# A change to a kernel

A Trainium2 kernel in raw Bass. Each change is traced through the code before it is run; then its result is given, and at the end why.

## The inputs

From the reference program:

~~~python
D_MODEL = 2048
BATCH = 1
SEQ = 512
DEPTH = 1
DEC_BATCH = 8
DEC_SEQ = 8
PAST_LEN = 2048
PAGE_SIZE = 128
ATT_HEADS = 16
ATT_HEAD_DIM = 64
D_ATT = ATT_HEADS * ATT_HEAD_DIM
Q_BLOCK = 128
D_SSM = D_MODEL
SSM_HEAD_DIM = 64
SSM_HEADS = D_SSM // SSM_HEAD_DIM
SSM_GROUPS = 8
SSM_STATE = 128
CONV_WIDTH = 4
CONV_DIM = D_SSM + 2 * SSM_GROUPS * SSM_STATE
SSD_CHUNK = 128
PEER_HEADS = 8
N_KEYS = 128
N_EXPERTS = N_KEYS * N_KEYS
PK_DIM = 256
PK_HALF = PK_DIM // 2
PK_TOPK = 16
PEER_BLOCK = 128
IN_SIZES = (D_ATT, D_ATT, D_ATT, ATT_HEADS, D_SSM, CONV_DIM, SSM_HEADS, D_MODEL, D_MODEL)
N_IN = 3 * D_ATT + ATT_HEADS + D_SSM + CONV_DIM + SSM_HEADS + 2 * D_MODEL
DEEPNORM_ALPHA = (2 * DEPTH) ** 0.25
DEEPNORM_BETA = (8 * DEPTH) ** -0.25
NORM_EPS = 1e-5
CACHE_FORGET_BIAS = 7.0
kernel_name = 'fox_mamba2_peer_hybrid_step'
~~~

The reference program's inputs, by name, type and shape:

~~~text
x_prompt: float32 [1, 512, 2048]
x_sample: float32 [8, 8, 2048]
cache_k: float32 [1, 160, 128, 16, 64]
cache_v: float32 [1, 160, 128, 16, 64]
cache_logf: float32 [1, 160, 128, 16]
state_ssm: float32 [1, 8, 32, 64, 128]
state_conv: float32 [1, 8, 3, 4096]
page_table: int32 [8, 16]
w_in: float32 [1, 2048, 13360]
b_fgate: float32 [1, 16]
conv_w: float32 [1, 4, 4096]
conv_b: float32 [1, 4096]
dt_bias: float32 [1, 32]
a_log: float32 [1, 32]
d_skip: float32 [1, 32]
ssm_norm_w: float32 [1, 2048]
w_br_att: float32 [1, 1024, 2048]
w_br_ssm: float32 [1, 2048, 2048]
w_out: float32 [1, 2048, 2048]
ln1_g: float32 [1, 2048]
ln1_b: float32 [1, 2048]
w_query: float32 [1, 2048, 2048]
sub_keys: float32 [1, 8, 2, 128, 128]
expert_u: float32 [1, 16384, 2048]
expert_v: float32 [1, 16384, 2048]
ln2_g: float32 [1, 2048]
ln2_b: float32 [1, 2048]
~~~

## The kernel

This version passes the check below. Parts that the changes do not touch are left out, as marked.

~~~python
from contextlib import ExitStack
import concourse.bass as bass
from concourse import mybir
F32 = mybir.dt.float32
F32R = mybir.dt.float32r
I32 = mybir.dt.int32
U32 = mybir.dt.uint32
ALU = mybir.AluOpType
ACT = mybir.ActivationFunctionType
AX = mybir.AxisListType.X
ds = bass.ds
P = 128
D = 2048
KT = D // P
TP, NB, TB = 512, 8, 8
TS = NB * TB
# ... lines 17 to 20 left out
SH, SG, SR, SN = 32, 8, 4, 128
PAGES, PAGE = 16, 128
PH, NK, TOPK = 8, 128, 16
PICKS = PH * TOPK
# ... lines 25 to 31 left out
class Tools:
# ... lines 33 to 35 left out
    def pool_sem(self, name):
        return self.whole.enter_context(self.nc.semaphore(name))
    def sem(self, name):
        self.sems.append(self.ctx.enter_context(self.nc.semaphore(name)))
        return self.sems[-1]
# ... lines 41 to 55 left out
    def hold(self, eng, name):
        if name not in self.held:
            self.held[name] = self.sem("held_" + name)
        eng.sem_inc(self.held[name], 1)
# ... lines 60 to 62 left out
def project_and_prompt(nc, tl, io, dr):
# ... lines 64 to 77 left out
    tile_of = lambda r, t: X0 + 8 * r + CONV.index(t) if t in CONV else Z0 + 12 * r + PLAIN.index(t)
    with ExitStack() as ctx:
        sb = lambda n, s, d=F32: ctx.enter_context(nc.sbuf_tensor(n, s, d))
# ... lines 81 to 87 left out
        acc = ctx.enter_context(nc.psum_tensor("a_acc", [P, 8, 512], F32))
# ... lines 89 to 97 left out
        flight = tl.pool_sem("a_flight")
# ... lines 99 to 101 left out
        v_stored = tl.pool_sem("a_v_stored")
# ... lines 103 to 141 left out
        x_flight = tl.pool_sem("f_flight")
# ... lines 143 to 157 left out
        o_flight = tl.pool_sem("d_flight")
# ... lines 159 to 169 left out
        with nc.Block() as block:
            @block.sync
            def _(sp):
# ... lines 173 to 201 left out
                def body(r, t):
# ... lines 203 to 206 left out
                    if t in CONV:
                        c = CONV.index(t)
# ... lines 209 to 302 left out
            def _(act):
# ... lines 304 to 361 left out
                def exps(r, s):
# ... lines 363 to 366 left out
                    nc.scalar.activation(pr[:, s % 2, 0:n], p_s[:, s % 2, 0:n], ACT.Exp, bias=sm[:, s % 2, 1:2], accum_out=sm[:, s % 2, 2:3]
# ... lines 368 to 379 left out
                def body(r, t, last=False):
# ... lines 381 to 392 left out
                    if t - 1 in CONV:
                        silu(r, CONV.index(t - 1))
# ... lines 395 to 426 left out
            def _(dve):
# ... lines 428 to 517 left out
                def conv(r, t):
                    c = CONV.index(t)
# ... lines 520 to 543 left out
                def body(r, t, last=False):
                    s = step_of(t)
                    first = type(r) is int and r == 0
                    if s is not None and not (first and s == 0):
# ... lines 548 to 553 left out
                    if s is not None and not (first and s == 0):
                        normalize(*back(r, s, 1))
                    if t % 5 == 2 and not (first and t == 2):
# ... lines 557 to 590 left out
            def _(pool):
                def store(tau, r=0):
# ... lines 593 to 597 left out
                    if late and tau - FIRST in CONV:
                        pool.wait_ge(conv_sum, 8 * r + CONV.index(tau - FIRST) + 1)
                        pool.sem_inc(stored[tau % RING], 16)
                        return
                    if late:
                        tl.hold(pool, "a_pool")
                        pool.dma_start(dr["uT"][ds(tile_of(r, tau - FIRST), 1)].rearrange("a p n -> (a p) n"), out[:, tau % RING, :]).then_inc(flight, 16)
                        pool.wait_ge(flight, 16 * 12 * r + 16 * (FIRST + 8 + PLAIN.index(tau - FIRST) + 1))
# ... lines 606 to 610 left out
                    pool.sem_inc(stored[tau % RING], 16)
                def store_head(h, k):
# ... lines 613 to 616 left out
                    pool.sem_inc(o_stored, 1)
                def store_conv(r, c):
# ... lines 619 to 624 left out
                    pool.sem_inc(x_stored, 1)
                def body(r, t):
                    if t - 1 in CONV:
                        store_conv(r, CONV.index(t - 1))
# ... lines 629 to 642 left out
def mamba_and_samples(nc, tl, io, dr):
# ... lines 644 to 650 left out
    with ExitStack() as ctx:
        sb = lambda n, s, d=F32: ctx.enter_context(nc.sbuf_tensor(n, s, d))
# ... lines 653 to 738 left out
        lf_in = tl.pool_sem("e_lf_in")
        k_in = [tl.pool_sem(f"e_k_in{s}") for s in range(RK)]
        v_in = [tl.pool_sem(f"e_v_in{s}") for s in range(RV)]
# ... lines 742 to 760 left out
        with nc.Block() as block:
            @block.sync
            def _(sp):
# ... lines 764 to 771 left out
                def load_sums(g):
                    for i in range(SR):
                        row = dr["cs"][SR * g + i:SR * g + i + 1, :]
                        sp.dma_start(csb[:, g % 2, i, :], row.to_broadcast([P, T])).then_inc(loaded[g % 2], 16)
# ... lines 776 to 827 left out
            def _(pool):
# ... lines 829 to 832 left out
                def page_k(b, c):
# ... lines 834 to 836 left out
                    pool.indirect_dma_start(kr[:, n % RK, :], None, io["cache_k"],
                                            bass.IndirectOffsetOnAxis(ik[:, n:n + 1], axis=0)).then_inc(k_in[n % RK], 16)
                def page_v(b, c):
# ... lines 840 to 842 left out
                    pool.indirect_dma_start(vr[:, n % RV, :], None, io["cache_v"],
                                            bass.IndirectOffsetOnAxis(ik[:, n:n + 1], axis=0)).then_inc(v_in[n % RV], 16)
                def forgets(c):
                    pool.indirect_dma_start(lf[:, c * PAGE:(c + 1) * PAGE], None, io["cache_f"],
                                            bass.IndirectOffsetOnAxis(il[:, c:c + 1], axis=0)).then_inc(lf_in, 16)
# ... lines 848 to 1046 left out
            def _(act):
# ... lines 1048 to 1065 left out
                for g in range(8):
# ... lines 1067 to 1069 left out
                    for u in range(4):
                        nc.scalar.activation(pr[:, u, :], e_ps[:, u, :], ACT.Exp, bias=st[:, 4:5], accum_out=st[:, 5 + u:6 + u]).then_inc(e_out, 1)
                    nc.scalar.activation(prn[:, :], sn[:, :], ACT.Exp, bias=st[:, 4:5], accum_out=st[:, 9:10]).then_inc(e_out, 1)
# ... lines 1073 to 1236 left out
def front(nc, tl, io, dr):
# ... lines 1238 to 1246 left out
    with ExitStack() as ctx:
        place = lambda c, n, s, d=F32: c.enter_context(nc.sbuf_tensor(n, s, d))
        sb = lambda n, s: place(ctx, n, s)
        def over(*named):
            with ExitStack() as c:
                return [place(c, *one) for one in named]
# ... lines 1253 to 1255 left out
        xal = place(ctx, "f_xal", [P, KA, T], F32R)
        xah = place(ctx, "f_xah", [P, KA, T], F32R)
# ... lines 1258 to 1261 left out
        xsl = place(ctx, "f_xsl", [P, KT, T], F32R)
        xsh = place(ctx, "f_xsh", [P, KT, T], F32R)
# ... lines 1264 to 1266 left out
        mixL = place(ctx, "f_mixL", [P, KT, T], F32R)
        w, = over(("f_w", [P, RW, W]))
        wl = place(ctx, "f_wl", [P, RW, W], F32R)
        wh = place(ctx, "f_wh", [P, 2, W], F32R)
# ... lines 1271 to 1274 left out
        acc = ctx.enter_context(nc.psum_tensor("f_acc", [P, 8, 512], F32))
        junk = (x1T[:, :, 2 * P:3 * P], junkB)
# ... lines 1277 to 1292 left out
        tok_in = [tl.pool_sem(f"f_tok_in{j}") for j in range(5)]
# ... lines 1294 to 1307 left out
        q_stored = [tl.pool_sem(f"f_q_stored{k}") for k in range(4)]
        tok_stored = tl.pool_sem("f_tok_stored")
        turned_stored = [tl.pool_sem(f"f_turned_stored{j}") for j in range(5)]
# ... lines 1311 to 1318 left out
        with nc.Block() as block:
# ... lines 1320 to 1447 left out
            def _(act):
# ... lines 1449 to 1466 left out
                def square(j):
# ... lines 1468 to 1471 left out
                    nc.scalar.activation(junk[j >= 2][0:n, :, :], rr[0:n, j, :].rearrange("p (k c) -> p k c", c=P), ACT.Square,
                                         bias=st[0:n, j, 5:6], accum_out=st[0:n, j, 6:7]).then_inc(squares, 1)
# ... lines 1474 to 1544 left out
            def _(dve):
# ... lines 1546 to 1576 left out
                def add_residual(g, c, i, item):
# ... lines 1578 to 1585 left out
                    v.scalar_tensor_tensor(part, part, ALPHA, acc[0:n, out_bank(g, c, i), :], ALU.mult, ALU.add,
                                           accum_out=st[0:n, j, c:c + 1]).then_inc(summed, 1)
# ... lines 1588 to 1671 left out
            def _(pool):
# ... lines 1673 to 1678 left out
                    n = rows_of(j)
                    pool.wait_ge(copied, 4 * j + 4)
                    pool.dma_start(dr["x1T"][:, :, j * P:j * P + n].rearrange("k p n -> p k n"), x1T[:, :, j * P:j * P + n]
                                   ).then_inc(turned_stored[j], 16)
                def store_query(m):
                    lo, hi = COLS[m // NTL]
                    pool.wait_ge(q_out, m + 1)
                    pool.dma_start(dr["qT"][m % NTL, :, lo:hi], qo[:, m % 4, 0:hi - lo]).then_inc(q_stored[m % 4], 16)
                pool.wait_ge(item_done, O1)
                for j in range(5):
                    n = rows_of(j)
                    pool.dma_start(rr[0:n, j, :], io["x_tok"][j * P:j * P + n, :]).then_inc(tok_in[j], 16)
                for j in range(2):
                    store_tile(j)
                for j in range(2):
                    store_turned(j)
                for m in range(NTL):
                    store_query(m)
                    if m in (5, 7, 8):
                        store_tile((2, 3, 4)[(5, 7, 8).index(m)])
                    if m in (9, 11, 13):
                        store_turned((2, 3, 4)[(9, 11, 13).index(m)])
                for m in range(NTL, 2 * NTL):
                    store_query(m)
                pool.wait_ge(tok_stored, 80)
                for j in range(5):
                    pool.wait_ge(turned_stored[j], 16)
                for k in range(4):
                    pool.wait_ge(q_stored[k], 16 * 8)
def peer(nc, tl, io, dr):
    S = 2 * PH
    R = 8
    UN = 16
    ORDER = (0, 4, 1, 2, 3)
# ... lines 1713 to 1718 stand in the diff
    NG = NK * NK // (2 * P)
# ... lines 1720 to 1729 stand in the diff
            with ExitStack() as c:
                return [c.enter_context(nc.sbuf_tensor(n, sh, d)) for n, sh, d in named]
        qt = sb("i_qt", [P, S, P])
        sk, s1 = over(("i_sk", [P, S, NK], F32), ("i_s1", [P, S, NK], F32))
        hb = sb("i_hb", [P, 2, 2, NV])
        wb = sb("i_wb", [P, 2, 2, NV])
        gh = sb("i_gh", [P, 2, 2, NV], F32R)
        gl = sb("i_gl", [P, 2, 2, NV], F32R)
        tv, ti, tf, bv, bi, ba, bf, ex, ef = over(
            ("i_tv", [P, S, TOPK], F32), ("i_ti", [P, S, TOPK], U32), ("i_tf", [P, S, TOPK], F32), ("i_bv", [P, PH, TOPK], F32),
            ("i_bi", [P, PH, TOPK], U32), ("i_ba", [P, PH, TOPK], U32), ("i_bf", [P, 2, PH, TOPK], F32), ("i_ex", [P, 2, PICKS], F32),
            ("i_ef", [P, PICKS], F32))
        sum3 = sb("i_sum3", [P, D])
# ... lines 1743 to 1750 stand in the diff
        xT, ho = over(("i_xT", [P, KT, ND], F32), ("i_ho", [P, 4, ND], F32))
        vh = sb("i_vh", [P, 2, D], F32R)
        vl = sb("i_vl", [P, 2, D], F32R)
        ut = sb("i_ut", [P, RU, KT * P])
        gb = ut[:, RU - 2:RU, :]
        row = sb("i_row", [P, R, D])
        x1 = sb("i_x1", [P, 2, D])
        junk = sb("i_junk", [P, 512])
        st = sb("i_st", [P, 5, 10])
        ps = ctx.enter_context(nc.psum_tensor("i_ps", [P, 8, 512], F32))
        p_s, p_h = ps[:, 0:2, :], ps[:, 2:4, :]
        acc = ps[:, 4:8, :].rearrange("p a n -> p (a n)")
        rest = {0: x1[:, 0, :], 4: x1[:, 1, :], 3: x1[:, 0, :], 1: x1[:, 1, :], 2: qt.rearrange("p a b -> p (a b)")}
        sums = {0: acc, 4: acc, 3: sum3[:, :], 1: ps[:, 0:4, :].rearrange("p a n -> p (a n)"), 2: acc}
        const_in = tl.sem("i_const_in")
        gb_in = tl.sem("i_gb_in")
        q_in = tl.sem("i_q_in")
        scored = tl.sem("i_scored")
        s_copied = tl.sem("i_s_copied")
        routed = tl.sem("i_routed")
        best = tl.sem("i_best")
        gate_e = tl.sem("i_gate_e")
        gates_out = tl.sem("i_gates_out")
        x1_in = [tl.sem(f"i_x1_in{k}") for k in range(2)]
        q_first = [tl.sem(f"i_q_first{k}") for k in range(2)]
        xT_in = [tl.sem(f"i_xT_in{k}") for k in range(4)]
        ut_in = [tl.sem(f"i_ut_in{k}") for k in range(RU)]
        e_done = tl.sem("i_e_done")
        h_out = tl.sem("i_h_out")
# ... lines 1780 to 1786 stand in the diff
        moved = tl.pool_sem("i_moved")
        hi_out = tl.sem("i_hi_out")
        hi_in = tl.sem("i_hi_in")
        joined = tl.sem("i_joined")
        hw_in = [tl.sem(f"i_hw_in{k}") for k in range(2)]
        act_g = tl.sem("i_act_g")
        mul_out = tl.sem("i_mul_out")
        gh_out = tl.sem("i_gh_out")
        gl_out = tl.sem("i_gl_out")
        v_in = [tl.sem(f"i_v_in{k}") for k in range(RV)]
        vh_out = tl.sem("i_vh_out")
        vl_out = tl.sem("i_vl_out")
        v_done = tl.sem("i_v_done")
        tile_done = tl.sem("i_tile_done")
        x1_last = tl.sem("i_x1_last")
        mean_out = tl.sem("i_mean_out")
        squares = tl.sem("i_squares")
        var_out = tl.sem("i_var_out")
        root_out = tl.sem("i_root_out")
        normed = tl.sem("i_normed")
        y_out = tl.sem("i_y_out")
        rows_of = lambda j: TT[j][1]
        place = {j: p for p, j in enumerate(ORDER)}
        done = {j: p for p, j in enumerate(FIN)}
        first_v = {0: P + HP, 4: 2 * P + HP, LATE: 3 * P}
        h_flat = dr["Ha"].rearrange("g p r n -> (g p r n)").unsqueeze(1)
        w_flat = dr["Wd"].rearrange("g p r n -> (g p r n)").unsqueeze(1)
        v_rows = io["expert_v"].rearrange("(g p r) d -> g r p d", p=P, r=2)
        adds_by = lambda e: 0 if e < 6 else min(PICKS, (e - 5) * 9 // 8)
        gelu_at = [5] + [4 + 16 * u * 8 // 9 for u in range(1, 8)]
        with nc.Block() as block:
            @block.sync
            def _(sp):
                for half in range(2):
                    ks = slice(8 * half, 8 * half + 8)
                    sp.dma_start(qt[:, ks, :], dr["qT"][ks, :, 0:P].rearrange("k p n -> p k n")).then_inc(q_first[half], 16)
                    sp.dma_start(sk[:, ks, :], io["keysT"][:, ks, :]).then_inc(q_first[half], 16)
                for e in range(2):
                    sp.dma_start(ut[:, e, :], io["u_tiles"][e].rearrange("p k n -> p (k n)")).then_inc(ut_in[e], 16)
                    if e == 0:
                        for q in range(4):
                            ks = slice(4 * q, 4 * q + 4)
                            sp.dma_start(xT[:, ks, :], dr["x1T"][ks, :, P:4 * P].rearrange("k p n -> p k n")).then_inc(xT_in[q], 16)
                sp.dma_start(iota[:, :], io["iota16"]).then_inc(const_in, 16)
                sp.dma_start(tcol[:, :], io["tcol"]).then_inc(const_in, 16)
                sp.dma_start(x1[:, 0, :], dr["x1"][0:P, :]).then_inc(x1_in[0], 16)
                for e in range(2, RU):
                    sp.dma_start(ut[:, e, :], io["u_tiles"][e].rearrange("p k n -> p (k n)")).then_inc(ut_in[e], 16)
                def keys(p):
                    j, n = ORDER[p], rows_of(ORDER[p])
                    sp.wait_ge(scored, 2 * p)
                    sp.dma_start(qt[:, :, 0:n], dr["qT"][:, :, j * P:j * P + n].rearrange("k p n -> p k n")).then_inc(q_in, 16)
                def gate_tiles(n):
                    if n >= 2:
                        sp.wait_ge(gl_out, n - 1)
                    sp.dma_start(hb[:, n % 2, :, :], dr["Ha"][n, :, :, 0:NV]).then_inc(hw_in[n % 2], 16)
                    sp.dma_start(wb[:, n % 2, :, :], dr["Wd"][n]).then_inc(hw_in[n % 2], 16)
                def load_v(e):
                    if e < RV:
                        sp.wait_ge(e_done, NE + (-6, -5, -2, -1)[e] + 1 + 4)
                    else:
                        sp.wait_ge(vl_out, e - RV + 1)
                    sp.dma_start(ut[:, (e + 2) % RV, :], v_rows[e // 2, e % 2]).then_inc(v_in[e % RV], 16)
                def store_y(j):
                    n, p = rows_of(j), done[j]
                    sp.wait_ge(normed, p + 1)
                    sp.dma_start(dr["y"][j * P:j * P + n, :], rest[j][0:n, :]).then_inc(y_out, 16)
                def tiles(lo, hi):
# ... lines 1855 to 1861 stand in the diff
                            gate_tiles(1)
                        sp.wait_ge(e_done, e - RU + 1 + 4)
                        sp.dma_start(ut[:, e % RU, :], io["u_tiles"][e].rearrange("p k n -> p (k n)")).then_inc(ut_in[e % RU], 16)
                keys(1)
                for half in range(2):
                    sp.dma_start(x1[half * TS:half * TS + TS, 1, :], dr["x1"][TP:T, :]).then_inc(x1_in[1], 16)
                tiles(0, SCORES_AT[1] + 1)
                keys(2)
                tiles(SCORES_AT[1] + 1, SCORES_AT[2] + 1)
                keys(3)
                tiles(SCORES_AT[2] + 1, SCORES_AT[3] + 1)
                keys(4)
                tiles(SCORES_AT[3] + 1, 16)
                load_v(0)
                load_v(1)
                sp.wait_ge(e_done, NE - 2 + 4)
                for i, name in enumerate(("ln2_g", "ln2_b")):
                    sp.dma_start(gb[:, i, :], io[name].to_broadcast([P, D])).then_inc(gb_in, 16)
                load_v(2)
                load_v(3)
                sp.wait_ge(hi_out, 1)
                sp.dma_start(qt[0:TS, :, :].rearrange("p a b -> p (a b)"), x1[TS:P, 1, :]).then_inc(hi_in, 16)
                for m in range(4):
                    sp.wait_ge(h_stored[m], 16 * (NE // 4))
                gate_tiles(2)
                for e in range(4, NE):
                    load_v(e)
                    if e % 2 == 1 and e // 2 + 1 < NG:
                        gate_tiles(e // 2 + 1)
                    if e == 14:
                        store_y(0)
                    if e == 18:
                        sp.wait_ge(y_out, 16)
                        sp.dma_start(rest[LATE], dr["x1"][LATE * P:LATE * P + P, :]).then_inc(x1_in[0], 16)
# ... lines 1896 to 1906 left out
            def _(pe):
                pe.sem_inc(e_done, 4)
# ... lines 1909 to 1946 left out
                        if e == NE - 1:
                            last.then_inc(tile_done, 1)
                    if e < NE - 1:
                        last.then_inc(v_done, 1)
                scores(0)
                edges = [0] + [SCORES_AT[p] for p in range(1, 5)] + [16]
                for p in range(1, 6):
                    dense(edges[p - 1], edges[p])
                    if p < 5:
                        scores(p)
                for e in range(NE):
                    dense_v(e)
            @block.scalar
            def _(act):
                act.sem_inc(h_out, 2)
                def copy_scores(p):
                    n = rows_of(ORDER[p])
                    act.wait_ge(routed, p)
                    for half in range(2):
                        act.wait_ge(scored, 2 * p + half + 1)
                        nc.scalar.copy(s1[0:n, 8 * half:8 * half + 8, :].rearrange("p a b -> p (a b)"),
                                       p_s[0:n, :, :].rearrange("p a n -> p (a n)")).then_inc(s_copied, 1)
                def gate(p):
                    j, n = ORDER[p], rows_of(ORDER[p])
                    act.wait_ge(best, p + 1)
                    nc.scalar.activation(gt[0:n, j, :], gt[0:n, j, :], ACT.Exp).then_inc(gate_e, 1)
                def evict(e):
                    m = e % 4
                    act.wait_ge(e_done, e + 1 + 4)
                    if e >= 4:
                        act.wait_ge(h_stored[m], 16 * (e // 4))
                    nc.scalar.copy(ho[:, m, :], p_h[:, e % 2, 0:ND]).then_inc(h_out, 1)
                    act.wait_ge(h_out, e + 1 + 2)
                    act.dma_start(dr["Ha"][e // 2, :, e % 2, :], ho[:, m, :]).then_inc(h_stored[m], 16)
# ... lines 1981 to 1987 stand in the diff
                def gate_hi(n):
                    act.wait_ge(mul_out, n + 1)
                    if n >= 2:
                        act.wait_ge(v_done, 2 * n - 2)
                    nc.scalar.copy(gh[:, n % 2, :, :], hb[:, n % 2, :, :]).then_inc(gh_out, 1)
                def v_hi(e):
                    act.wait_ge(v_in[e % RV], 16 * (e // RV) + 16)
                    if e >= 2:
                        act.wait_ge(v_done, e - 1)
                    nc.scalar.copy(vh[:, e % 2, :], ut[:, (e + 2) % RV, :]).then_inc(vh_out, 1)
                def square(j):
                    n, p = rows_of(j), done[j]
                    act.wait_ge(mean_out, p + 1)
                    for q in range(4):
                        act.drain()
                        last = nc.scalar.activation(junk[0:n, :], rest[j][0:n, 512 * q:512 * q + 512], ACT.Square,
                                                    bias=st[0:n, j, 1:2], accum_out=st[0:n, j, 2 + q:3 + q])
                    last.then_inc(squares, 1)
                def root(j):
                    n, p = rows_of(j), done[j]
                    act.wait_ge(var_out, p + 1)
                    nc.scalar.activation(st[0:n, j, 8:9], st[0:n, j, 7:8], ACT.Sqrt).then_inc(root_out, 1)
                copy_scores(0)
                for r in range(16):
                    for p in range(5):
                        if GATE_AT[p] == r:
                            gate(p)
                        if p and SCORES_AT[p] == r:
# ... lines 2016 to 2025 stand in the diff
                            gate_gelu(1)
                        evict(8 * r + e)
                gate_hi(0)
                act.wait_ge(e_done, NE + 4)
                for m in range(4):
                    act.wait_ge(h_stored[m], 16 * (NE // 4))
                v_hi(0)
                for e in range(NE):
                    n = e // 2
                    if e + 1 < NE:
                        v_hi(e + 1)
                    if e % 2 == 0 and n + 1 < NG:
                        gate_hi(n + 1)
                    if e % 2 == 1 and n + 2 < NG:
                        gate_gelu(n + 2)
                    for u in range(8):
                        if gelu_at[u] == e:
                            gelus(u)
                    if e == 1:
                        square(0)
                    if e == 3:
                        root(0)
                    if e == 7:
                        square(4)
                    if e == 9:
                        root(4)
                    if e == 121:
                        square(LATE)
                    if e == 123:
                        root(LATE)
                for j in DENSE:
                    square(j)
                for j in DENSE:
                    root(j)
            @block.vector
            def _(dve):
                v = nc.vector
                dve.sem_inc(row_used, R)
# ... lines 2064 to 2079 left out
                def one_half(n, half):
                    four = [n, PH, TOPK, TOPK]
                    eq = s1[0:n, :, :].rearrange("p (h k) (a b) -> p h (k a) b", k=2, b=TOPK)
# ... lines 2083 to 2089 left out
                    v.tensor_tensor(eq, iota[0:n, :].unsqueeze(1).unsqueeze(1).to_broadcast(four),
                                    bf[0:n, half, :, :].unsqueeze(3).to_broadcast(four), ALU.is_equal)
                    dve.drain()
                    tfh = tf[0:n, :, :].rearrange("p (h k) a -> p h k a", k=2)[:, :, half, :]
                    v.tensor_tensor(eq, eq, tfh.unsqueeze(2).to_broadcast(four), ALU.mult)
                    dve.drain()
                    v.tensor_reduce(ex[0:n, half, :], eq.rearrange("p h k a -> p (h k) a"), AX, ALU.add)
                    dve.drain()
                def route(p, part):
                    j, n = ORDER[p], rows_of(ORDER[p])
                    four = [n, PH, TOPK, TOPK]
                    gv = gt[0:n, j, :].rearrange("p (h k) -> p h k", h=PH)
                    if part == 0:
                        dve.wait_ge(s_copied, 2 * p + 1)
                        top16(n, lambda i: s1[0:n, i, :], 0, 8, tv, ti)
                    if part == 1:
                        dve.wait_ge(s_copied, 2 * p + 2)
                        top16(n, lambda i: s1[0:n, i, :], 8, 16, tv, ti)
                        v.tensor_copy(tf[0:n, :, :], ti[0:n, :, :])
                        halves = tv[0:n, :, :].rearrange("p (h k) a -> p h k a", k=2)
                        cand = s1[0:n, :, :].rearrange("p (h k) (a b) -> p h (k a) b", k=2, b=TOPK)
                        v.tensor_tensor(cand, halves[:, :, 0, :].unsqueeze(3).to_broadcast(four),
                                        halves[:, :, 1, :].unsqueeze(2).to_broadcast(four), ALU.add)
                        dve.drain()
                    wide = lambda i: s1[0:n, 2 * i:2 * i + 2, :].rearrange("p a b -> p (a b)")
                    if part == 2:
                        top16(n, wide, 0, 4, bv, bi)
                    if part == 3:
                        top16(n, wide, 4, 8, bv, bi)
                        v.tensor_tensor(gv, bv[0:n, :, :], bv[0:n, :, 0:1].to_broadcast([n, PH, TOPK]), ALU.subtract).then_inc(best, 1)
                    if part == 4:
                        if p == 0:
                            dve.wait_ge(const_in, 32)
                        one_half(n, 0)
                    if part == 5:
                        one_half(n, 1)
# ... lines 2126 to 2131 stand in the diff
                    if part == 6:
                        dve.wait_ge(gate_e, p + 1)
                        v.tensor_reduce(sm[0:n, 0, :], gv, AX, ALU.add)
                        dve.drain()
                        v.reciprocal(sm[0:n, 1, :], sm[0:n, 0, :])
                        dve.drain()
                        v.tensor_tensor(gv, gv, sm[0:n, 1, :].unsqueeze(2).to_broadcast([n, PH, TOPK]), ALU.mult)
                        dve.drain().then_inc(gates_out, 1)
                def residual(j, count):
                    dve.wait_ge(x1_in[place[j]], count)
                    v.tensor_copy(acc, rest[j])
                    dve.drain()
# ... lines 2144 to 2161 stand in the diff
                    v.tensor_tensor(hb[:, n % 2, :, :], hb[:, n % 2, :, :], wb[:, n % 2, :, :], ALU.mult).then_inc(mul_out, 1)
                def gate_lo(n):
                    dve.wait_ge(gh_out, n + 1)
                    v.tensor_tensor(gl[:, n % 2, :, :], hb[:, n % 2, :, :], gh[:, n % 2, :, :], ALU.subtract).then_inc(gl_out, 1)
                def v_lo(e):
                    dve.wait_ge(vh_out, e + 1)
                    v.tensor_tensor(vl[:, e % 2, :], ut[:, (e + 2) % RV, :], vh[:, e % 2, :], ALU.subtract).then_inc(vl_out, 1)
                def mean(j):
                    n = rows_of(j)
                    dve.drain()
                    v.tensor_scalar(st[0:n, j, 1:2], st[0:n, j, 0:1], -1.0 / D, None, ALU.mult).then_inc(mean_out, 1)
                def finish(j):
                    n = rows_of(j)
                    rr = rest[j][0:n, :]
                    if j in (0, LATE):
                        dve.wait_ge(x1_in[0], 16 if j == 0 else 32)
                    if j in (4, 1):
                        dve.wait_ge(x1_in[1], 32 if j == 4 else 48)
                    if j == 2:
                        dve.wait_ge(x1_last, 16)
                    if j in DENSE:
                        dve.wait_ge(tile_done, j)
                    more = {"accum_out": st[0:n, j, 0:1]} if j != 4 else {}
                    v.scalar_tensor_tensor(rr, rr, ALPHA, sums[j][0:n, :], ALU.mult, ALU.add, **more)
                    if j == 4:
                        v.tensor_copy(x1[TS:P, 1, :], acc[TS:P, :]).then_inc(hi_out, 1)
                        dve.drain()
                    else:
                        mean(j)
                def join_halves():
                    rr = x1[0:TS, 1, :]
                    dve.wait_ge(hi_in, 16)
                    v.scalar_tensor_tensor(rr, rr, 1.0, qt[0:TS, :, :].rearrange("p a b -> p (a b)"), ALU.mult, ALU.add,
                                           accum_out=st[0:TS, 4, 0:1]).then_inc(joined, 1)
                    mean(4)
                def variance(j):
                    n, p = rows_of(j), done[j]
                    dve.wait_ge(squares, p + 1)
                    v.tensor_reduce(st[0:n, j, 6:7], st[0:n, j, 2:6], AX, ALU.add)
                    dve.drain()
                    v.tensor_scalar(st[0:n, j, 7:8], st[0:n, j, 6:7], 1.0 / D, EPS, ALU.mult, ALU.add).then_inc(var_out, 1)
                def norm(j, part):
                    n, p = rows_of(j), done[j]
                    rr = rest[j][0:n, :]
                    if part == 0:
                        dve.wait_ge(root_out, p + 1)
                        dve.wait_ge(gb_in, 32)
                        v.reciprocal(st[0:n, j, 9:10], st[0:n, j, 8:9])
                        dve.drain()
                        v.tensor_scalar(rr, rr, st[0:n, j, 1:2], st[0:n, j, 9:10], ALU.add, ALU.mult)
                    if part == 1:
                        v.tensor_tensor(rr, rr, gb[0:n, 0, :], ALU.mult)
                    if part == 2:
                        v.tensor_tensor(rr, rr, gb[0:n, 1, :], ALU.add)
# ... lines 2216 to 2222 stand in the diff
                    if c in GATES_AT:
                        route(GATES_AT[c], 6)
                for part in range(6):
                    route(0, part)
                residual(0, 16)
                for c in range(16):
                    for k in range(8):
                        dot(0, 8 * c + k, 8 * c + k)
                    hooks(c)
                dve.drain().then_inc(u_dots, 1)
                residual(4, 32)
                for c in range(16, 24):
                    for k in range(8):
                        dot(4, 8 * (c - 16) + k, 8 * c + k)
                    hooks(c)
                dve.drain().then_inc(u_dots, 1)
                coefs(0, 0, PICKS, 1)
                for c in range(24, 40):
                    for k in range(8):
                        add(0, 8 * (c - 24) + k)
                    hooks(c)
                finish(0)
                dve.wait_ge(moved, 32)
                coefs(4, 0, HP, 2)
                for c in range(40, 48):
                    for k in range(8):
                        add(4, 8 * (c - 40) + k)
                    hooks(c)
                gate_mul(0)
                gate_mul(1)
                finish(4)
                v_lo(0)
                gate_lo(0)
                for e in range(NE):
# ... lines 2257 to 2261 left out
                    if e % 2 == 1 and n + 2 < NG:
                        gate_mul(n + 2)
                    for k in range(adds_by(e - 1), adds_by(e)):
                        if k % UN == 0:
                            coefs(LATE, k, k + UN, 3 + k // UN)
                        add(LATE, k)
                    if e == 2:
                        variance(0)
                    if e in (4, 5, 6):
                        norm(0, e - 4)
                    if e == 3:
                        join_halves()
                    if e == 8:
                        variance(4)
                    if e in (10, 11, 12):
                        norm(4, e - 10)
                    if e == 120:
                        finish(LATE)
                    if e == 122:
                        variance(LATE)
                    if e in (124, 125, 126):
                        norm(LATE, e - 124)
                for j in DENSE:
                    finish(j)
                for j in DENSE:
                    variance(j)
                for j in DENSE:
                    for part in range(3):
                        norm(j, part)
            @block.gpsimd
            def _(pool):
                def gather(m, table, index):
                    pool.wait_ge(row_used, m + 1)
# ... lines 2295 to 2312 stand in the diff
                tl.clear_last(pool)
                pool.wait_ge(routed, 1)
                for k in range(PICKS):
                    gather(k, io["expert_u"], ei[:, 0, k:k + 1])
                pool.wait_ge(gates_out, 2)
                pool.dma_start(ei[TS:P, 4, 0:HP], ei[0:TS, 4, HP:PICKS]).then_inc(moved, 16)
                pool.dma_start(gt[TS:P, 4, 0:HP], gt[0:TS, 4, HP:PICKS]).then_inc(moved, 16)
                pool.wait_ge(moved, 32)
                for k in range(HP):
                    gather(P + k, io["expert_u"], ei[:, 4, k:k + 1])
                    scatters(P + k)
                for k in range(PICKS):
                    gather(first_v[0] + k, io["expert_v"], ei[:, 0, k:k + 1])
                    scatters(first_v[0] + k)
                for k in range(HP):
                    gather(first_v[4] + k, io["expert_v"], ei[:, 4, k:k + 1])
                    scatters(first_v[4] + k)
                pool.wait_ge(routed, 5)
                for m in range(4):
                    pool.wait_ge(h_stored[m], 16 * (NE // 4))
                for k in range(UN):
                    pick(k)
                for k in range(R):
                    gather(first_v[LATE] + k, io["expert_v"], ei[:, LATE, k:k + 1])
                for k in range(PICKS):
                    if k + UN < PICKS:
                        pick(k + UN)
                    if k >= R:
                        gather(first_v[LATE] + k, io["expert_v"], ei[:, LATE, k:k + 1])
OUTS = {"y": (T, D), "kT_out": (8, P, T), "v_tok": (T, DA), "logfT": (AH, T), "ssm_pT": (SG, P, 2 * P),
        "ssm_sT": (SG, P, NB, 2 * P), "convT": (32, P, 27)}
SCRATCH = {"uT": (NT, P, T), "xcT": (32, P, T), "cum": (AH, T), "ncum": (AH, T), "cs": (SH, T), "facg": (SG, P, 60), "mT": (KT, P, T),
           "attT": (8, P, T), "mixT": (KT, P, T), "x1": (T, D), "x1T": (KT, P, T), "qT": (KT, P, T),
           "Ha": (P // 2, P, 2, 3 * P), "Wd": (P // 2, P, 2, 2 * P)}
# ... lines 2347 to 2351 left out
    tl = Tools(nc, whole)
# ... lines 2353 to 2356 left out
def kernel(**inputs):
# ... lines 2358 to 2361 left out
    a = {k: np.asarray(v) for k, v in inputs.items()}
# ... lines 2363 to 2371 left out
    misc = np.concatenate([fg, zeros(D, 16), dt, zeros(D, 64)], axis=1)
    w_all = np.concatenate([misc, q, k, xbc, z, ga, gs], axis=1)
    pairs = lambda w: w.reshape(SG, 2, P).transpose(0, 2, 1)
    conv_par = np.concatenate([a["conv_w"][0].T, a["conv_b"][0][:, None], a["state_conv"][0].transpose(2, 0, 1).reshape(4096, 3 * NB)],
                              axis=1).reshape(32, P, 5 + 3 * NB)
    group_par = np.concatenate([pairs(np.repeat(a["d_skip"][0], 64)), pairs(a["ssm_norm_w"][0])], axis=2)
# ... lines 2378 to 2396 left out
    arrays = {
# ... lines 2398 to 2403 left out
        "iota16": np.broadcast_to(np.arange(TOPK, dtype=f32), (P, TOPK)),
# ... lines 2405 to 2408 left out
        "pages_by_head": np.repeat(a["page_table"][:, ::-1], AH, axis=0),
        "w_ba": tiles(a["w_br_att"][0]), "w_bs": tiles(a["w_br_ssm"][0]),
        "w_out": a["w_out"][0].reshape(KT, P, D).transpose(1, 0, 2), "w_query": tiles(a["w_query"][0]),
        "keysT": a["sub_keys"][0].reshape(2 * PH, NK, P).transpose(2, 0, 1),
# ... lines 2413 to 2418 left out
    arrays = {n: np.ascontiguousarray(w) for n, w in arrays.items()}
    nc = bacc.Bacc("TRN2", target_bir_lowering=False, num_devices=1)
    io = {n: nc.dram_tensor("in_" + n, w.shape, mb.dt.from_np(w.dtype), kind="ExternalInput").ap() for n, w in arrays.items()}
    dr = {n: nc.dram_tensor("out_" + n, s, F32, kind="ExternalOutput").ap() for n, s in OUTS.items()}
    dr.update({n: nc.dram_tensor("tmp_" + n, s, F32, kind="Internal").ap() for n, s in SCRATCH.items()})
    build(nc, io, dr)
    r = run(nc, [{"in_" + n: w for n, w in arrays.items()}], core_ids=[0]).results[0]
# ... lines 2426 to 2437 left out
~~~

## The check

Each version is built for the chip and then run in the instruction-level simulator with its race detector on. The run must end, and the outputs must be finite and agree with the reference within bounds. A version can fail by a data race, a semaphore race, a deadlock, NaN or inf, wrong values, a read of memory that it has not written, or a refusal by the build. The simulator fills memory that was never written with NaN and refuses most reads of bytes that still belong to an earlier tile. The race detector takes semaphore waits and drains, with what follows from them, as order. Queue order serves between TensorE's matmuls and transposes, except in the row-tile case below; on another engine it does not order a compute instruction's write after an earlier compute instruction's read, whatever the distance. It also counts as data races, when nothing orders them, two engines on one PSUM bank and 32-partition quadrant, reads included; two matmuls from different row tiles of one tiling mode into one bank and quadrant; and two Pool instructions in which different Q7 cores both read or both write the same 16 partitions, the cores being counted from each operand's start partition. A wait on an engine's compute instruction covers its earlier compute instructions. Most reads of SBUF or PSUM bytes last written under another tensor's name are refused, padding included.

## Change 1, to the kernel above

~~~diff
--- before.py
+++ after.py
@@ -1713,6 +1713,7 @@
     FIN = (0, 4, 3, 1, 2)
     DENSE = (1, 2)
     LATE = 3
+    SLOT = {0: 0, 4: 1, LATE: 2}
     ND = 3 * P
     NV = 2 * P
     RV = 4
@@ -1720,10 +1721,11 @@
     HP = PICKS // 2
     NE = NK * NK // P
     RU = 6
-    SCORES_AT = {1: 1, 2: 4, 3: 7, 4: 11}
-    GATE_AT = {0: 1, 1: 3, 2: 6, 3: 10, 4: 14}
-    ROUTE_AT = {0: 1, 11: 2, 21: 3, 33: 4}
-    GATES_AT = {6: 0, 8: 1, 19: 2, 30: 3, 43: 4}
+    SCORES_AT = {1: 1, 2: 3, 3: 6, 4: 11}
+    GATE_AT = {0: 1, 1: 3, 2: 5, 3: 8, 4: 14}
+    ROUTE_AT = {0: 1, 8: 2, 17: 3, 33: 4}
+    GATES_AT = {6: 0, 8: 1, 15: 2, 24: 3, 43: 4}
+    SUMS_AT = {16: 0, 25: 1}
     with ExitStack() as ctx:
         sb = lambda n, s, d=F32: ctx.enter_context(nc.sbuf_tensor(n, s, d))
         def over(*named):
@@ -1743,8 +1745,10 @@
         ei = sb("i_ei", [P, 5, PICKS], I32)
         hx = sb("i_hx", [P, 5, PICKS], I32)
         gt = sb("i_gt", [P, 5, PICKS])
-        hs = sb("i_hs", [P, 5, PICKS])
-        cf = sb("i_cf", [P, 5, PICKS])
+        ed = sb("i_ed", [P, 2, PICKS])
+        gd = sb("i_gd", [P, 2, PICKS])
+        hs = sb("i_hs", [P, 3, PICKS])
+        cf = sb("i_cf", [P, 3, PICKS])
         sm = sb("i_sm", [P, 2, PH])
         iota = sb("i_iota", [P, TOPK])
         tcol = sb("i_tcol", [P, 3])
@@ -1780,7 +1784,8 @@
         h_stored = [tl.sem(f"i_h_stored{k}") for k in range(4)]
         row_in = [tl.pool_sem(f"i_row_in{k}") for k in range(R)]
         row_used = tl.sem("i_row_used")
-        added = tl.pool_sem("i_added")
+        placed = tl.pool_sem("i_placed")
+        gates_summed = tl.sem("i_gates_summed")
         pick_in = [tl.pool_sem(f"i_pick_in{k}") for k in range(2)]
         u_dots = tl.sem("i_u_dots")
         gelu_out = tl.sem("i_gelu_out")
@@ -1855,7 +1860,7 @@
                     for e in range(max(8 * lo, RU), 8 * hi):
                         if e == NE - 6:
                             sp.wait_ge(routed, 5)
-                            sp.wait_ge(added, 16 * 2 * PICKS)
+                            sp.wait_ge(placed, 16 * 2 * PICKS)
                             for m in range(4):
                                 sp.wait_ge(h_stored[m], 16)
                             gate_tiles(0)
@@ -1981,7 +1986,7 @@
                 def gelus(u):
                     a, b = UN * u, UN * u + UN
                     act.wait_ge(pick_in[u % 2], 256 * (u // 2 + 1))
-                    nc.scalar.activation(cf[:, LATE, a:b], hs[:, LATE, a:b], ACT.Gelu).then_inc(gelu_out, 1)
+                    nc.scalar.activation(cf[:, SLOT[LATE], a:b], hs[:, SLOT[LATE], a:b], ACT.Gelu).then_inc(gelu_out, 1)
                 def gate_gelu(n):
                     act.wait_ge(hw_in[n % 2], 32 * (n // 2) + 32)
                     nc.scalar.activation(hb[:, n % 2, :, :], hb[:, n % 2, :, :], ACT.Gelu).then_inc(act_g, 1)
@@ -2016,10 +2021,10 @@
                             copy_scores(p)
                     if r == 7:
                         act.wait_ge(u_dots, 1)
-                        nc.scalar.activation(cf[:, 0, :], hs[:, 0, :], ACT.Gelu).then_inc(gelu_out, 1)
+                        nc.scalar.activation(cf[:, SLOT[0], :], hs[:, SLOT[0], :], ACT.Gelu).then_inc(gelu_out, 1)
                     if r == 12:
                         act.wait_ge(u_dots, 2)
-                        nc.scalar.activation(cf[:, 4, 0:HP], hs[:, 4, 0:HP], ACT.Gelu).then_inc(gelu_out, 1)
+                        nc.scalar.activation(cf[:, SLOT[4], 0:HP], hs[:, SLOT[4], 0:HP], ACT.Gelu).then_inc(gelu_out, 1)
                     for e in range(8):
                         if r == 15 and e == 5:
                             gate_gelu(0)
@@ -2126,6 +2131,8 @@
                         v.scalar_tensor_tensor(ef[0:n, :], ex[0:n, 0, :], float(NK), ex[0:n, 1, :], ALU.mult, ALU.add)
                         dve.drain()
                         v.tensor_copy(ei[0:n, j, :], ef[0:n, :])
+                        if j in DENSE:
+                            v.tensor_copy(ed[:, DENSE.index(j), :], ef[:, :])
                         if p >= 2:
                             v.tensor_scalar(hx[0:n, j, :], ef[0:n, :], float(ND if j == LATE else NV), tcol[0:n, j - 1:j], ALU.mult, ALU.add)
                         dve.drain().then_inc(routed, 1)
@@ -2144,18 +2151,18 @@
                 def dot(j, k, m):
                     dve.wait_ge(row_in[m % R], 16 * (m // R + 1))
                     v.tensor_tensor_reduce(row[:, m % R, :], row[:, m % R, :], acc, 1.0, 0.0, ALU.mult, ALU.add,
-                                           hs[:, j, k:k + 1]).then_inc(row_used, 1)
+                                           hs[:, SLOT[j], k:k + 1]).then_inc(row_used, 1)
                 def add(j, k):
                     m = first_v[j] + k
                     dve.wait_ge(row_in[m % R], 16 * (m // R + 1))
                     if k == 0:
-                        v.tensor_scalar(sums[j], row[:, m % R, :], cf[:, j, 0:1], None, ALU.mult).then_inc(row_used, 1)
+                        v.tensor_scalar(sums[j], row[:, m % R, :], cf[:, SLOT[j], 0:1], None, ALU.mult).then_inc(row_used, 1)
                     else:
-                        v.scalar_tensor_tensor(sums[j], row[:, m % R, :], cf[:, j, k:k + 1], sums[j], ALU.mult, ALU.add).then_inc(row_used, 1)
+                        v.scalar_tensor_tensor(sums[j], row[:, m % R, :], cf[:, SLOT[j], k:k + 1], sums[j], ALU.mult, ALU.add).then_inc(row_used, 1)
                     dve.drain()
                 def coefs(j, a, b, count):
                     dve.wait_ge(gelu_out, count)
-                    v.tensor_tensor(cf[:, j, a:b], cf[:, j, a:b], gt[:, j, a:b], ALU.mult)
+                    v.tensor_tensor(cf[:, SLOT[j], a:b], cf[:, SLOT[j], a:b], gt[:, j, a:b], ALU.mult)
                     dve.drain()
                 def gate_mul(n):
                     dve.wait_ge(act_g, n + 1)
@@ -2216,7 +2223,18 @@
                     dve.drain()
                     if part == 2:
                         dve.sem_inc(normed, 1)
+                def sum_gates(i, h):
+                    for k in range(TOPK * h, TOPK * h + TOPK):
+                        q = k % 4 * PICKS
+                        v.scalar_tensor_tensor(junk[:, q:q + PICKS], ed[:, i, :], ed[:, i, k:k + 1], gt[:, DENSE[i], :],
+                                               ALU.is_equal, ALU.mult, accum_out=gd[:, i, k:k + 1])
+                        if k % 4 == 3:
+                            dve.drain()
+                    dve.sem_inc(gates_summed, 1)
                 def hooks(c):
+                    for first, i in SUMS_AT.items():
+                        if first <= c < first + PH:
+                            sum_gates(i, c - first)
                     for first, p in ROUTE_AT.items():
                         if first <= c < first + 6:
                             route(p, c - first)
@@ -2295,18 +2313,18 @@
                     pool.indirect_dma_start(row[:, m % R, :], None, table, bass.IndirectOffsetOnAxis(index, axis=0)
                                             ).then_inc(row_in[m % R], 16)
                 def pick(k):
-                    pool.indirect_dma_start(hs[:, LATE, k:k + 1], None, h_flat,
+                    pool.indirect_dma_start(hs[:, SLOT[LATE], k:k + 1], None, h_flat,
                                             bass.IndirectOffsetOnAxis(hx[:, LATE, k:k + 1], axis=0)).then_inc(pick_in[k // UN % 2], 16)
                 def scatter(s):
-                    j, k = DENSE[s // PICKS], s % PICKS
-                    if k == 0:
-                        pool.wait_ge(gates_out, place[j] + 1)
-                    if k % TOPK == 0 and s > 0:
-                        pool.wait_ge(added, 16 * s)
-                    pool.indirect_dma_start(w_flat, bass.IndirectOffsetOnAxis(hx[:, j, k:k + 1], axis=0), gt[:, j, k:k + 1], None,
-                                            compute_op=ALU.add).then_inc(added, 16)
+                    i, k = s // PICKS, s % PICKS
+                    if k % TOPK == 0:
+                        pool.wait_ge(gates_summed, s // TOPK + 1)
+                        if s > 0:
+                            pool.wait_ge(placed, 16 * s)
+                    pool.indirect_dma_start(w_flat, bass.IndirectOffsetOnAxis(hx[:, DENSE[i], k:k + 1], axis=0), gd[:, i, k:k + 1], None
+                                            ).then_inc(placed, 16)
                 def scatters_by(m):
-                    return 0 if m < 168 else PICKS * (m - 167) // 88 if m < 256 else min(2 * PICKS, PICKS + PICKS * (m - 255) // 120)
+                    return 0 if m < 144 else PICKS * (m - 143) // 88 if m < 232 else min(2 * PICKS, PICKS + m - 231)
                 def scatters(m):
                     for s in range(scatters_by(m - 1), scatters_by(m)):
                         scatter(s)
~~~

### Trace

1. The diff, hunk by hunk.
 - `SLOT = {0: 0, 4: 1, LATE: 2}` is a new index map.
 - `SCORES_AT`, `GATE_AT`, `ROUTE_AT` and `GATES_AT` move the routing of positions 2 and 3 earlier. `SUMS_AT = {16: 0, 25: 1}` is new.
 - `hs` and `cf` shrink from 5 to 3 rows. `ed` and `gd`, `[P, 2, PICKS]` each, are new.
 - `added` becomes `placed` (pool_sem), and `gates_summed` is new (tl.sem).
 - SP's wait at `e == NE - 6` is on `placed`.
 - `gelus`, the two ACT Gelus, `dot`, `add`, `coefs` and `pick` index through `SLOT`.
 - Route part 5 copies `ef` to `ed` for dense tiles.
 - `sum_gates` on DVE uses `ed`, `gt`, `junk` and `gd`, and is hooked at 16..23 and 25..32.
 - `scatter` is now a plain write of `gd` and has a new schedule `scatters_by`.

2. Space. `hs` and `cf` each lose 2*128*4 = 1024 bytes per partition, 2048 in all. `ed` and `gd` each add 1024. The net is zero.

3. Slots. Printed users of `hs`/`cf` are `dot(0)`, `dot(4)`, `add(0/4/LATE)`, `coefs(0/4/LATE)`, ACT's Gelus and `pick`. Keys 0, 4 and 3 are all in `SLOT`. `gt` and `ei` keep five rows and keep index j. No printed dense call uses `hs` or `cf`.

4. DVE order of routing. `ORDER = (0,4,1,2,3)`, so p=2 is tile 1 (`ed` row 0) and p=3 is tile 2 (row 1). Route p=1 runs at c=0..5, p=2 at 8..13, p=3 at 17..22, p=4 at 33..38. Part 6 runs at 6, 8, 15, 24 and 43 for p=0..4. The ranges do not overlap, so `s1`, `tv` and `bv` are not shared by two routes. At c=8, `route(2,0)` precedes `route(1,6)`; part 6 touches only `gv` and `sm`, so nothing is lost.

5. Can ACT and DVE wait on each other?
 - ACT r=1: gate(0), copy_scores(1) waits `routed` 1 (before c=0).
 - r=3: gate(1) needs `best` 2 (c=3), and copy_scores(2) needs `routed` 2 (c=5). DVE needs its result only at c=8.
 - r=5: gate(2) needs `best` 3 (c=11). DVE needs `gate_e` 3 at c=15.
 - r=6: copy_scores(3) needs `routed` 3 (c=13). DVE needs `s_copied` 7 at c=17.
 - r=7: `u_dots` 1 follows c=15. This would cycle if gate(2) came later than r=7, but it is at r=5.
 - r=8: gate(3) needs `best` 4 (c=20), used at c=24.
 - r=11: copy_scores(4) needs `routed` 4 (c=22), used at c=33.
 - r=12: `u_dots` 2 follows c=23, and its Gelu is needed before c=40.
 - r=14: gate(4) needs c=36, used at c=43.
 Every ACT wait is on an earlier DVE point than the point needing its result. No cycle.

6. SP and PE. PE's edges become 0,1,3,6,11,16. SP issues tiles r<2, then keys(2) waiting `scored` 4, which scores(1) gives after dense r<1. Then tiles r=2,3, keys(3) waiting `scored` 6 (scores(2), after r<3). Then r=4..6, keys(4) waiting `scored` 8 (scores(3), after r<6). Each needed weight load is already issued. Keys(3) is issued before the r=4 loads, so PE's query for scores(3) is present. The PE body of `scores` is left out. ACT copies at r equal to the PE edge, before evicting that r, so the pairing is preserved.

7. `ed`. `v.tensor_copy(ed[:, DENSE.index(j), :], ef[:, :])` reads all 128 partitions. Tiles 1 and 2 have 128 rows (576 tokens, only tile 4 is 64 rows), so `ef` is fully written. The drain before it orders the read after the `ef` write, and the drain with `routed` orders its own write. `ed` row 0 is ready at c=13, row 1 at c=22. First reads are at c=16 and c=25.

8. `gt` for the sums. Normalised gates end in `dve.drain().then_inc(gates_out, 1)` at c=15 and c=24. Sums start at 16 and 25, and `hooks` runs sums first but in a later c. Both are ordered. The Pool `moved` DMA touches only `gt[..., 4, ...]`.

9. `junk` and `gd`. q = 0, 128, 256, 384 for k%4 = 0..3, so four writes fill the 512 columns disjointly, then a drain. k=4 reuses q=0 after that drain. h=7 covers k=112..127, so columns 0..127 of `gd` are all written. ACT's `square(0)` writes `junk` after `mean_out` 1, issued after finish(0), later than c=39, so DVE's writes at c<=32 are ordered before it. `junk` is never read.

10. Operand legality and value. The `scalar_tensor_tensor` has fp32 SBUF inputs starting at partition 0 and an fp32 [P,1] scalar. It computes (ed == ed_k) * gt. Expert ids are below 16384, exact in fp32. Does the accumulator add when op1 is `mult`? Existing uses all have op1 `add`. The Trainium skill's Vector page speaks of an accumulator output but does not say which operation this instruction folds by. If it adds, each `gd` is the token's total weight for that expert. This stays a residual uncertainty.

11. `gates_summed`. The bare `dve.sem_inc` follows a drain, since k=16h+15 has k%4 == 3. A plain increment alone would not be a completion signal, as the PSUM page of the Trainium skill warns; here the drain has already made the engine idle. Pool waits s//16+1: s=0 waits 1, s=112 waits 8, s=128 waits 9, s=240 waits 16. Total increments are 16.

12. Does Pool block on `gates_summed` before feeding DVE? Sum (0,h) finishes at c=16+h, needing rows through 8*(16+h)+7 = 135+8h. Scatter s=16h comes first at m = 144+11h, after that gather is issued, and 144+11h exceeds 135+8h. For i=1, rows through 207+8h are needed and s=128+16h comes at m=232+16h. At m=231 the count is 128*88//88 = 128, so the branches join. At m=359 it reaches 256, and Pool's loops run to m=383. All 256 scatters are issued.

13. SP at e=122 waits `placed` 16*256 = 4096. Gather 359 needs `row_used` 360, meaning 352 rows used, up to c=43. That chunk needs gate(4) at ACT r=14, before PE needs tile 122 in r=15. No cycle.

14. Plain scatter instead of accumulation. `hx` has a token term from `tcol`, distinct per partition, so one DMA names each element once. Duplicate experts occur across heads. Each batch of 16 is one head, whose picks are distinct (a,b) pairs, so its writes are disjoint. At each next head `pool.wait_ge(placed, 16 * s)` requires every earlier increment, so writes of a duplicate are ordered, and both carry the same total. Untouched elements of `Wd` need zeros as before; the zeroing is not among the printed lines. A detector judging indirect writes by the whole tensor would object to a batch of 16, though the real addresses are disjoint.

15. `Wd` readers. `gate_tiles(0)` follows the wait for 4096, the full total. `hx` and `gd` reads by Pool come after DVE's increment, and later DVE writes go to other columns. Renaming to `placed` leaves no printed use of `added`.

16. Weighing. No certain fault was found. The riskiest new access is the non-accumulating scatter into `Wd`; it is closed by `pool.wait_ge(placed, 16 * s)` at each head together with the complete sums in `gd`. What remains is the accumulator's operation with a `mult` second op and how indirect writes are judged. The forecast is that it passes.

Verdict before the run: it passes the check (chance of passing: 84 in 100).

### Result

The version passed the check. It also gave the right result on a Trainium2 chip.

## Why change 1 passed

A near version failed with a data race:

~~~text
RaceCondition: Single-core race (core 0)
WRITE(i_junk) without proper synchronization with prior op WRITE(i_junk) which is DVE instruction #3037, but this WRITE is only synchronized with DVE instructions through #3020.
[cut]
~~~

From that version to this one:

~~~diff
--- before.py
+++ after.py
@@ -2226,7 +2226,10 @@
                 def sum_gates(i, h):
                     for k in range(TOPK * h, TOPK * h + TOPK):
-                        last = v.scalar_tensor_tensor(junk[:, 0:PICKS], ed[:, i, :], ed[:, i, k:k + 1], gt[:, DENSE[i], :],
-                                                      ALU.is_equal, ALU.mult, accum_out=gd[:, i, k:k + 1])
-                    last.then_inc(gates_summed, 1)
+                        q = k % 4 * PICKS
+                        v.scalar_tensor_tensor(junk[:, q:q + PICKS], ed[:, i, :], ed[:, i, k:k + 1], gt[:, DENSE[i], :],
+                                               ALU.is_equal, ALU.mult, accum_out=gd[:, i, k:k + 1])
+                        if k % 4 == 3:
+                            dve.drain()
+                    dve.sem_inc(gates_summed, 1)
                 def hooks(c):
                     for first, i in SUMS_AT.items():
~~~

The easiest place to break is `sum_gates`. Its unused elementwise product goes to `junk`, and DVE queue order does not count as order between two writes of the same bytes.

The near version sent all 16 products of a head to `junk[:, 0:PICKS]` and had an increment only on the last. The message reports WRITE(i_junk) against a prior DVE WRITE(i_junk), `#3037`, with synchronization only through `#3020`. The pair is likely two neighbouring products inside `sum_gates`; the message does not name the second instruction. The rule comes from the message and the stated check.

In this version `q = k % 4 * PICKS` gives columns 0, 128, 256 and 384, so four writes are disjoint in the 512-column tile. At `k % 4 == 3`, `dve.drain()` completes them before q returns to 0. The last k of each head, 16h+15, also meets that drain, so `dve.sem_inc(gates_summed, 1)` follows finished `gd` columns.

The plain scatter also holds: each `gd` column holds the token's whole weight for that expert, and `pool.wait_ge(placed, 16 * s)` separates heads.

The trace in hindsight. Step 9 decided it: disjoint `junk` quarters, then a drain before reuse, exactly what the near version lacked. Steps 11, 12 and 14 close the signal, the progress of Pool and the duplicate writes. Recounting the chunk numbers, the `s_copied`, `routed` and `best` values, 135+8h against 144+11h, 207+8h against 232+16h, and 352 used rows confirms them. 

The result settles step 10's doubt: with `ALU.mult` as second operation the accumulator sums as required, since the outputs were right in the check and on the chip. It also settles step 14's doubt about how the detector judges the batches. Steps 6 and 14 rested partly on left-out lines: the body of `scores`, the zeroing of `Wd` and the contents of `tcol`.

To carry over. When repeated DVE instructions with `accum_out` share a scratch output that nobody reads, check that each reuse of its bytes is separated by a drain or a wait, and that a following bare `sem_inc` comes after a drain or a wait that covers them.
